# A change to a kernel

A Trainium2 kernel in raw Bass. Each change is traced through the code before it is run; then its result is given, and at the end why.

## The inputs

From the reference program:

~~~python
D_MODEL = 1024
BATCH = 1
SEQ = 256
DEPTH = 2
EPS = 1e-6
MLA_HEADS = 8
MLA_Q_LORA = 256
MLA_KV_LORA = 128
MLA_NOPE = 128
MLA_ROPE = 64
MLA_V = 128
MLA_QK = MLA_NOPE + MLA_ROPE
MLA_IN = MLA_Q_LORA + MLA_KV_LORA + MLA_ROPE
ROPE_THETA = 10000.0
Q_BLOCK = 128
MLSTM_HEADS = 8
MLSTM_V = D_MODEL // MLSTM_HEADS
MLSTM_QK = MLSTM_V // 2
MLSTM_QK_TOT = MLSTM_HEADS * MLSTM_QK
MLSTM_V_TOT = MLSTM_HEADS * MLSTM_V
MLSTM_IN = 2 * MLSTM_QK_TOT + MLSTM_V_TOT + D_MODEL + 2 * MLSTM_HEADS
MLSTM_CHUNK = 64
CONV_W = 4
GATE_CAP = 15.0
D_FF = 7 * D_MODEL // 2
N_EXPERTS = 8
TOP_K = 2
N_EVEN = (DEPTH + 1) // 2
N_ODD = DEPTH // 2
GRID_W = 64
HEAD_DIM = 64
ATT_Q_HEADS = 8
ATT_KV_HEADS = 2
ATT_Q_W = ATT_Q_HEADS * HEAD_DIM
ATT_KV_W = ATT_KV_HEADS * HEAD_DIM
HY_WIDTH = 512
HY_ORDER = 2
HY_BANDS = 16
HY_EMB = 1 + 2 * HY_BANDS
HY_FFN = 64
HY_FAST_DECAY = 0.3
HY_SLOW_DECAY = 1.5
HY_TARGET = 1e-2
GLA_HEADS = 4
GLA_DK = 64
GLA_DV = 128
GLA_RANK = 16
GLA_NORMALIZER = 16.0
def setup_inputs(seed=0):
    out = dict(first_inputs(seed))
    for name, value in second_inputs(seed + 1).items():
        if name != "x":
            out[name + "_2"] = value
    return out
def setup_inputs(seed=0):
    import zlib
    import numpy as np
    out = dict(_drawn_inputs(seed))
    spreads = {}
    factors = {'ln_mix_2': 2.943,
     'attn_qnorm_2': 8.0,
     'attn_knorm_2': 8.0,
     'hy_b1_2': 4.5,
     'hy_b2_2': 3.09,
     'hy_b3_2': 2.774,
     'hy_freq_2': 7.449,
     'gla_b_lr_2': 2.712,
     'gla_onorm_2': 6.929,
     'ln_x_2': 8.0,
     'ln_mem_2': 8.0,
     'x_qnorm_2': 8.0,
     'x_knorm_2': 8.0,
     'ln_mlp_2': 3.54}
    for name, (base, spread) in spreads.items():
        noise = np.random.default_rng([zlib.crc32(name.encode()), seed]).standard_normal(out[name].shape)
        drawn = base * np.exp(spread * noise) if base else spread * noise
        out[name] = jnp.asarray(drawn.astype(out[name].dtype))
    for name, factor in factors.items():
        out[name] = (out[name] * factor).astype(out[name].dtype)
    return out
~~~

## The kernel

This version passes the check below. Parts that the changes do not touch are left out, as marked.

~~~python
import itertools
import math
from contextlib import ExitStack, contextmanager
import numpy as np
import concourse.bass as bass
from concourse import mybir
F32 = mybir.dt.float32
BF16 = mybir.dt.bfloat16
F32R = mybir.dt.float32r
I32 = mybir.dt.int32
U32 = mybir.dt.uint32
ALU = mybir.AluOpType
ACT = mybir.ActivationFunctionType
AX = mybir.AxisListType
P = 128
T = 256
TT = T // P
D = 1024
KD = D // P
# ... lines 20 to 28 left out
def constants():
# ... lines 30 to 66 left out
    tn = tf / (T - 1)
# ... lines 68 to 80 left out
CONST = constants()
# ... lines 82 to 85 left out
        self.loads = loads or [(lambda t: t, ap)]
class Stream:
    def __init__(self):
        self.slabs, self.section = [], []
# ... lines 90 to 112 left out
def program(nc, A, out):
    ctx = ExitStack()
# ... lines 115 to 120 left out
        def vector(self, f):
            f(nc.vector)
# ... lines 123 to 127 left out
    def stage(*names):
        sems = [nc.alloc_semaphore(name=f"{n}_{nc.next_id()}", num=SEM0 + k) for k, n in enumerate(names)]
        yield (Direct(), *sems)
        nc.multi_engine_barrier(compute, sems_to_clear=range(SEM0, SEM0 + len(names)))
        for s in sems:
            nc.release_semaphore(s)
    @contextmanager
    def moe_stage(*names):
        sems = [nc.alloc_semaphore(name=f"{n}_moe", num=SEM0 + 45 + k) for k, n in enumerate(names)]
        with nc.Block() as block:
            yield (block, *sems)
    def sb(c, name, shape, dt=F32):
        return c.enter_context(nc.sbuf_tensor(f"{name}_{nc.next_id()}", shape, dt))
    class Steps:
        def __init__(self, engine, sem):
            self.engine, self.sem, self.n = engine, sem, 0
        def did(self, inst):
            self.n += 1
            inst.then_inc(self.sem, 1)
            return self.n
        def settle(self, n=None):
            self.engine.wait_ge(self.sem, self.n if n is None else n)
    with ctx:
        ctx.enter_context(nc.allow_non_contiguous_dma(reason="small vectors"))
        ps = ctx.enter_context(nc.psum_tensor("ps", [P, 8, 512], F32))
        def pinned(c, name, shape):
            start = -(-nc.sbuf_base // 32) * 32
            whole = sb(c, name, shape)
            low = nc.alloc_sbuf_tensor_at(f"{name}_low_{nc.next_id()}", shape, F32R, offset=start)
            return whole, low
        slots, slots_low = pinned(ctx, "slots", [P, NSLOT, 2048])
        w_hi = sb(ctx, "w_hi", [P, NHI, 2048], F32R)
        xh = sb(ctx, "x_hi", [P, KD, T], F32R)
        xl = sb(ctx, "x_lo", [P, KD, T], F32R)
        x_hi, x_lo = xh, xl
        res = sb(ctx, "res", [P, KD, T])
        K = {}
        ALWAYS = ("eye", "blocks64", "rot32", "rot16", "twice0", "twice1", "causal_add", "later", "gla_keep", "inv_freq")
# ... lines 166 to 172 stand in the diff
        w_hi_done, w_lo_done, w_used, x_in, eye_in, early_in, rows_in, late_in, memory_in, spectra_in, spectra_out, cleared, routed_in = (
# ... lines 174 to 179 stand in the diff
            return x.rearrange("p a n -> p (a n)")
        def wide(x, n):
            return x.unsqueeze(1).broadcast_to([P, n, x.shape[1]])
        stream = Stream()
# ... lines 184 to 186 left out
        def mlp_weights(gate, up, down, width):
            firsts = [w for w in (gate, up) if w is not None]
            def downs(g):
                stream.add(Slab(rows(down[256 * g:256 * (g + 1), :])))
# ... lines 191 to 213 left out
        BEFORE_MOE = len(stream.slabs)
# ... lines 215 to 254 left out
        def split_hi(act, upto, end=None):
# ... lines 256 to 264 left out
        def split_lo(dve, upto, end=None):
# ... lines 266 to 280 left out
        class Source:
            def __init__(self, whole, hi=None, lo=None, gain=None, width=None, rs=None, rcol=None, split=True):
# ... lines 283 to 286 left out
                step = 1 if gain is not None else 2
# ... lines 288 to 290 left out
        def fold_squares(pool, sq, squared, n, folded, done):
            pool.wait_ge(squared, n)
            for half in (4, 2, 1):
                step = pool.tensor_tensor(sq[:, 0:half, :], sq[:, 0:half, :], sq[:, half:2 * half, :], ALU.add)
# ... lines 295 to 300 left out
        def linear(srcs, items, extra=(), pool=None, hooks={}, side_banks=0):
# ... lines 302 to 309 left out
            batches, at = [], {}
# ... lines 311 to 320 left out
            with ExitStack() as c, stage("src_hi_done", "src_lo_done", "squared", "summed", "shifted", "rooted", "inverted", "turned", "columned",
# ... lines 322 to 325 left out
                sq = sb(c, "squares", [P, max(sum(s.kt for s in b) for b in batches), T]) if nn else None
                ms = [sb(c, "mean_square", [P, T]) for s in normed]
# ... lines 328 to 332 left out
                def _(engine):
                    if pool:
                        pool(engine)
                    done = 0
                    for j in range(nn):
                        if fold[j]:
                            done = fold_squares(engine, sq, squared, j + 1, folded, done)
                @block.tensor
                def _(pe):
                    p = 0
                    seen = set()
                    for j, (i, ps_, *_) in enumerate(items):
                        src, s = srcs[i], slabs[j]
                        wh, wl = split_weights(pe, s)
                        for number, (kind, what, width, engine, _out) in enumerate(ps_):
# ... lines 348 to 351 left out
                            tiles = what if kind == "fm" else range(TT)
# ... lines 353 to 465 left out
        def two(b):
            return b.rearrange("p (a n) -> p a n", a=2)
        def copy_to(dst):
            def f(engine, b, more):
                src = b[:, 0:dst.shape[1] * dst.shape[2]].rearrange("p (a n) -> p a n", a=dst.shape[1])
                return nc.vector.tensor_copy(dst, src)
            return f
        def scale_to(dst, rs):
            def f(engine, b, more):
                m = dst.shape[1]
                return nc.vector.tensor_tensor(dst, b[:, 0:m * T].rearrange("p (a n) -> p a n", a=m), wide(rs[:, :], m), ALU.mult)
            return f
        def scale_rows_to(dst, rcol):
            def f(engine, b, more):
                w = dst.shape[2]
                return nc.vector.tensor_tensor(dst, b[:, 0:TT * w].rearrange("p (t n) -> p t n", t=TT), rcol[:, :].unsqueeze(2).broadcast_to([P, TT, w]), ALU.mult)
            return f
        def add_to(dst):
            def f(engine, b, more):
                return nc.vector.tensor_tensor(dst, dst, b.rearrange("p (a n) -> p a n", a=dst.shape[1]), ALU.add)
# ... lines 486 to 492 left out
        def both(*fs):
            def f(engine, more):
                for g in fs:
# ... lines 496 to 503 stand in the diff
            with ExitStack() as c, stage("squared", "summed", "shifted", "rooted", "inverted", "scaled") as \
                    (block, squared, summed, shifted, rooted, inverted, scaled):
                sq = squares or [sb(c, "squares", [P, part[0].shape[1], T]) for part in parts]
                ms = means or [sb(c, "mean_square", [P, len(part[1]), T]) for part in parts]
# ... lines 508 to 514 left out
                def _(act):
                    for i, (src, groups, mat, width, gain, dst) in enumerate(parts):
                        act.activation(sq[i][:, :, :], src, ACT.Square).then_inc(squared, 1)
                    for i in range(len(parts)):
                        act.wait_ge(shifted, i + 1)
                        act.activation(ms[i][:, :, :], ms[i][:, :, :], ACT.Sqrt).then_inc(rooted, 1)
                @block.tensor
                def _(pe):
                    for i, (src, groups, mat, width, gain, dst) in enumerate(parts):
                        pe.wait_ge(squared, i + 1)
# ... lines 525 to 528 left out
                        mm.then_inc(summed, 1)
                @block.vector
                def _(dve):
                    for i, (src, groups, mat, width, gain, dst) in enumerate(parts):
                        g = len(groups)
                        dve.wait_ge(summed, i + 1)
# ... lines 535 to 546 left out
        def transposes(items, needs=None):
# ... lines 548 to 563 left out
                def _(act):
                    for g in range(0, len(items), 2):
                        act.wait_ge(turned, g + 1)
                        dst, b = outs(g)
                        act.activation(dst, b, ACT.Copy).then_inc(act_out, 1)
                @block.vector
                def _(dve):
                    for g in range(1, len(items), 2):
                        dve.wait_ge(turned, g + 1)
                        dst, b = outs(g)
                        dve.tensor_copy(dst, b).then_inc(dve_out, 1)
# ... lines 575 to 578 left out
                def _(pe):
                    for k in range(n):
                        pe.matmul(bank(k)[:, 0:T], rot[:, :], src[:, k, :], start=True, stop=True).then_inc(swapped, 1)
# ... lines 582 to 595 left out
                def _(pe):
                    for i, (m, src, dst) in enumerate(pairs):
                        pe.matmul(bank(i)[:, 0:T], m, src, start=True, stop=True).then_inc(made, 1)
                @block.vector
                def _(dve):
                    for i, (m, src, dst) in enumerate(pairs):
                        dve.wait_ge(made, i + 1)
                        dve.tensor_copy(dst, bank(i)[:, 0:T]).then_inc(outed, 1)
        def attention(heads, scale, causal, qs=None):
# ... lines 605 to 722 left out
        def mlp(src, gated, width, store=False):
# ... lines 724 to 732 left out
            at = {step: i for i, step in enumerate(plan)}
            after_first = {at["first", g, F - 1] + 1: g for g in range(NG)}
            with ExitStack() as c, stage("src_hi_done", "src_lo_done", "squared", "summed", "shifted", "rooted", "inverted",
# ... lines 736 to 738 left out
                sq = sb(c, "squares", [P, KD, T])
# ... lines 740 to 752 left out
                def _(pe):
                    for i, (kind, g, n) in enumerate(plan):
                        if kind == "first" and g >= 2 and n == 0:
                            pe.wait_ge(hidden, g - 1)
                        if kind == "down":
                            pe.wait_ge(hidden_lo_done, g + 1)
# ... lines 759 to 765 stand in the diff
                                for k in range(KD):
                                    if i == 0 and t == 0:
                                        pe.wait_ge(src_lo_done, k + 1)
                                    for q, (ww, xx) in enumerate(((wh, src.hi), (wh, src.lo), (wl, src.hi))):
                                        mm = pe.matmul(first_bank(g, n)[:, t * T:(t + 1) * T], ww[:, k, t * P:(t + 1) * P], xx[:, k, :],
                                                       start=(k == 0 and q == 0), stop=(k == KD - 1 and q == 2))
                            mm.then_inc(w_used, 1)
                        elif store:
# ... lines 774 to 787 left out
                        if i == 0:
                            pe.wait_ge(squared, 1)
                            for k in range(KD):
                                mm = pe.matmul(y_tile(0), ones[:, :], sq[:, k, :], start=(k == 0), stop=(k == KD - 1))
                            mm.then_inc(summed, 1)
# ... lines 793 to 872 left out
        def experts(gate, up, down, routed, after):
            RJ, RB, CB, htm_hi, htm_lo, jobs, row_number, col_number = routed
            W, G, NS, R, KH = 512, 7, 7, 6, 4
# ... lines 876 to 882 left out
            at = {slab: i for i, slab in enumerate(plan)}
            with ExitStack() as c, moe_stage(*[f"landed{s}" for s in range(NS)], "used", "hi_done", "lo_done", "src_hi_done", "src_lo_done",
# ... lines 885 to 899 left out
                Y, GATE, UP, TURN, MISC = (0, 1), (2, 4), (3, 5), 6, 7
# ... lines 901 to 906 left out
                def _(sp):
                    def body(j):
                        e = sp.value_load(jobs[0:1, bass.ds(j, 1)], min_val=0, max_val=NE - 1)
                        gw, uw, dw = (w[:, bass.ds(e, 1)].rearrange("p e k n -> p (e k) n") for w in (gate, up, down))
                        for i, (kind, g, n) in enumerate(plan):
                            sp.wait_ge(used, SLABS * j + i + 1)
                            if kind == "first":
# ... lines 914 to 916 left out
                            sp.dma_start(raw[i % NS].rearrange("p (k n) -> p k n", k=src.shape[1]), src).then_inc(landed[i % NS], 16)
                    sp.wait_ge(used, NS)
                    n = passes(sp, body)
                    for s in range(AHEAD):
                        sp.wait_ge(used, SLABS * n + s + 1)
                        fetch(sp, after + s)
# ... lines 923 to 929 stand in the diff
                            b = bank((GATE, UP)[half][1])
                            for k in range(4 * half, 4 * half + 4):
                                terms = [(t, part) for t in range(TT) for part in (htm_hi, htm_lo)]
# ... lines 933 to 1038 left out
                def _(dve):
# ... lines 1040 to 1054 left out
                    def body(j):
# ... lines 1056 to 1062 left out
                        for i, (kind, g, n) in enumerate(plan):
# ... lines 1064 to 1066 left out
                            dve.tensor_tensor(low[i % NS], raw[i % NS], his[i % R].bitcast(F32), ALU.subtract).then_inc(lo_done, 1)
# ... lines 1068 to 1087 left out
                    dve.memset(hid[:, 1:2], 0.0).then_inc(added, 1)
                    choose(0)
                    source(0)
                    n = passes(dve, body)
# ... lines 1092 to 1120 stand in the diff
                            for t in range(TT):
# ... lines 1122 to 1173 stand in the diff
            with ExitStack() as c:
                fb, pq = (sb(c, n, [P, 2, TT, 512]) for n in ("filters", "combined"))
                ab = sb(c, "sizes", [P, 2, TT, 512])
                F = sb(c, "spectra", [P, 4, 512])
                sc = sb(c, "scale", [P, 512])
                U = [(l, o) for l in range(2) for o in range(2)]
                N = len(U)
                with stage("made", "windowed", "lag0", "mixed", "absd", "added", "summed", "shifted", "inverted", "transformed", "out") as \
                        (block, made, windowed, lag0, mixed, absd, added, summed, shifted, inverted, transformed, outed):
                    @block.tensor
                    def _(pe):
                        def make(i):
                            l, o = U[i]
                            for d in range(2):
                                for t in range(TT):
                                    if i:
                                        pe.wait_ge(windowed, 4 * (i - 1) + 2 * d + t + 1)
                                    pe.matmul(bank(2 * d + t), h2[:, l, t:T:2], w3s[l][:, (2 * o + d) * 512:(2 * o + d + 1) * 512],
                                              start=True, stop=True).then_inc(made, 1)
# ... lines 1193 to 1197 left out
                        pe.wait_ge(*needs)
# ... lines 1199 to 1215 left out
                    def _(dve):
# ... lines 1217 to 1234 left out
                        def scale(i):
                            dve.wait_ge(summed, i + 1)
                            if i:
                                dve.wait_ge(outed, 4 * i)
                            dve.tensor_scalar(sc[:, :], bank(7), EPS, None, ALU.add).then_inc(shifted, 1)
                            dve.wait_ge(shifted, i + 1)
                            dve.reciprocal(sc[:, :], sc[:, :]).then_inc(inverted, 1)
                        def store(i):
                            dve.wait_ge(inverted, i + 1)
                            if i:
                                dve.wait_ge(spectra_out, 16 * i)
                            for n in range(4):
                                dve.wait_ge(transformed, 4 * i + n + 1)
                                dve.tensor_tensor(F[:, n, :], bank(4 + n), sc[:, :], ALU.mult).then_inc(outed, 1)
# ... lines 1249 to 1306 left out
                def _(act):
                    for o in range(2):
                        act.wait_ge(turned, o + 1)
                        act.activation(u[:, 0, :], turn_bank(o, 0), ACT.Copy).then_inc(act_out, 1)
# ... lines 1311 to 1346 left out
        def layer(l):
            hconv = lambda j, k: vector("hy_conv", 36 * l + 12 * j + k)
            skip = lambda o, m: vector("skip", 8 * l + 4 * o + m)
            with ExitStack() as c:
# ... lines 1351 to 1361 left out
                            def f(act, more):
                                act.wait_ge(cleared, 7 + 3 * l)
                                for j in slabs:
                                    act.wait_ge(more["emptied"], j + 1)
                                    for k in (2 * j, 2 * j + 1):
                                        act.activation(hc[:, k, :], hy[:, k, 0:T], ACT.Copy, scale=hconv(0, k)).then_inc(more["first_tap"], 1)
# ... lines 1368 to 1390 left out
                with ExitStack() as c1:
# ... lines 1392 to 1395 left out
                    with ExitStack() as c2:
# ... lines 1397 to 1400 left out
                            def f(act, more):
                                act.activation(og[:, 2 * k:2 * k + 2, :], og[:, 2 * k:2 * k + 2, :], ACT.Silu).then_inc(more["gate_open"], 1)
# ... lines 1403 to 1412 left out
                        with ExitStack() as c3:
                            turn_q, turn_k = sb(c3, "turn_q", [P, P]), sb(c3, "turn_k", [P, P])
                            cos_q, cos_k = sb(c3, "cos_q", [P, T]), sb(c3, "cos_k", [P, T])
                            sq = sb(c3, "squares", [P, 5, T])
# ... lines 1417 to 1422 left out
                                    dve.tensor_scalar(cos_[:, :], axial_cos, vector(g, l), None, ALU.mult).then_inc(more["tables"], 1)
                            def side_square(first, n, evicted):
                                def f(act, more):
                                    act.wait_ge(more["emptied"], evicted)
                                    act.activation(sq[:, first:first + n, :], aq[:, first:first + n, :], ACT.Square).then_inc(more["squared"], 1)
# ... lines 1428 to 1548 left out
                    sq = sb(c1, "square", [P, P])
# ... lines 1550 to 1600 left out
                    def carry(dve, more):
                        dve.wait_ge(more["grown"], 1)
                        st = Steps(dve, more["carried"])
                        for i in range(3):
                            tiles = [(d, p, order[d][i], order[d][i + 1]) for d in range(2) for p in range(2)]
# ... lines 1606 to 1609 left out
                            for d, p, now, nxt in tiles:
                                t, at = 2 * d + p, now * 64 + (63 if d == 0 else 0)
# ... lines 1612 to 1627 left out
                        def f(dve, more):
                            for u in us:
                                dve.wait_ge(more["scored"], u + 1)
                                if u >= 4:
                                    dve.wait_ge(more["out"], u - 3)
                                dve.tensor_tensor(am[:, u % 4, :], bank(4 + u % 2)[:, 0:2 * P], K["gla_keep"][:, :], ALU.mult).then_inc(more["masked"], 1)
# ... lines 1634 to 1653 left out
                        def f(act, more):
                            act.wait_ge(more["out"], 4 * odd + 4)
                            for u in range(4 * odd, 4 * odd + 4):
                                tt, h = U[u]
                                if u:
                                    act.wait_ge(more["squared_o"], u)
                                act.activation(sq[:, :], bank(6 + odd)[:, (2 * tt + h // 2) * P:(2 * tt + h // 2 + 1) * P], ACT.Square, accum_out=stat[:, tt, h:h + 1]).then_inc(more["squared_o"], 1)
# ... lines 1661 to 1705 left out
            with ExitStack() as c:
# ... lines 1707 to 1709 left out
                with ExitStack() as c1:
# ... lines 1711 to 1713 left out
                    sq = sb(c1, "side_squares", [P, 2, 2, T])
                    rk = sb(c1, "root_k", [P, 2, T])
                    gain = sb(c1, "gain_product", [P, 2])
# ... lines 1717 to 1719 left out
                        def f(act, more):
                            act.wait_ge(more["emptied"], slab + 1)
                            if slab >= 2:
                                act.wait_ge(more["side_summed"], slab - 1)
                            act.activation(sq[:, slab % 2], src[:, 2 * h:2 * h + 2, :], ACT.Square).then_inc(more["side_squared"], 1)
# ... lines 1725 to 1758 left out
                        def f(dve, more):
                            dve.wait_ge(more["side_summed"], h + 5)
                            if h >= 2:
                                dve.wait_ge(more["inverted_k"], h - 1)
                            dve.tensor_scalar(rk[:, h % 2, :], bank(7)[:, h % 2 * T:(h % 2 + 1) * T], 1.0 / 256, EPS, ALU.mult, ALU.add).then_inc(more["shifted_k"], 1)
                        return f
                    def side_root_k(h):
                        def f(act, more):
                            act.wait_ge(more["shifted_k"], h + 1)
                            act.activation(rk[:, h % 2, :], rk[:, h % 2, :], ACT.Sqrt).then_inc(more["rooted_k"], 1)
# ... lines 1769 to 1812 left out
        def table(c, names):
            r = 0
            loads = []
# ... lines 1816 to 1847 left out
        def vector(name, i, n=1, rows_=P):
            r = where[name] + i
            return vectors[0:rows_, which[name], r:r + n]
        def gain_of(name, first):
            return lambda k: vector(name, first + k)
        with ExitStack() as c:
# ... lines 1854 to 1887 left out
                    def _(pool):
                        pool.memset(row_table[:, :, :], 0.0).then_inc(cleared, 1)
                        pool.memset(ones[:, :], 1.0).then_inc(set_, 1)
                        pool.memset(zeros[:, :], 0.0).then_inc(set_, 1)
# ... lines 1892 to 1914 left out
                    def _(dve):
                        for g in (1, 3):
                            dve.wait_ge(turned, g + 1)
                            dve.tensor_copy(flat(res[:, 2 * g:2 * g + 2, :]), bank(g)).then_inc(dve_out, 1)
            with ExitStack() as c1:
# ... lines 1920 to 1922 left out
                ang, nn, rr = sb(c1, "ang", [P, 2, T]), sb(c1, "turns", [P, 2, T]), sb(c1, "reduced", [P, 2, T])
                posf = sb(c1, "posf", [P, T])
                def angles(dve, more):
                    st = Steps(dve, more["step"])
# ... lines 1927 to 1931 left out
                def sines(act, more):
                    act.activation(cos[:, :], rr[:, 0, :], ACT.Sin).then_inc(more["sined"], 1)
                    act.activation(sin[:, :], rr[:, 1, :], ACT.Sin).then_inc(more["sined"], 1)
# ... lines 1935 to 1953 left out
                linear([lat_q, lat_kv], items, ("sined",), hooks={("act", 1): sines})
                rotate(rope, 5, K["rot32"], cos[:, :], sin[:, :])
# ... lines 1956 to 1958 left out
                    lo = h % 2 * 64
                    hd.append(([(qn[:, h, :], kn[:, h, :]), (qr[lo:lo + 64, h // 2, :], rope[lo:lo + 64, 4, :])],
                               (lambda kt, m, h=h: vv[:, kt, h * P:(h + 1) * P]), 0, o[:, h:h + 1, :]))
# ... lines 1962 to 1967 stand in the diff
                v = sb(c1, "v", [P, TT, NH, P + 1])
                qk = sb(c1, "qk", [P, 8, T])
                gtm = sb(c1, "gates_by_token", [P, TT, 16])
# ... lines 1971 to 1976 left out
                with ExitStack() as c2:
                    raw = sb(c2, "qk_raw", [P, 8, 3 + T])
# ... lines 1979 to 1988 left out
                        def f(dve, b, more):
                            return dve.tensor_tensor(v[:, :, 2 * k:2 * k + 2, 0:P], b.rearrange("p (t a n) -> p t a n", t=TT, a=2),
                                                     rcol[:, :].unsqueeze(2).unsqueeze(3).broadcast_to([P, TT, 2, P]), ALU.mult)
# ... lines 1992 to 1997 left out
                        def f(act, more):
                            act.activation(og[:, 2 * k:2 * k + 2, :], og[:, 2 * k:2 * k + 2, :], ACT.Sigmoid).then_inc(more["gate_open"], 1)
# ... lines 2000 to 2002 left out
                        def f(act, more):
                            act.wait_ge(cleared, 4)
                            act.wait_ge(more["emptied"], s + 1)
                            for k in (2 * s, 2 * s + 1):
                                act.activation(qk[:, k, :], raw[:, k, 0:T], ACT.Copy, scale=conv_w(0, k)).then_inc(more["tapped"], 1)
# ... lines 2008 to 2021 left out
                        def f(act, more):
                            for k in (2 * s, 2 * s + 1):
                                act.wait_ge(more["convolved"], 6 * s + 4 + k % 2 + 1)
                                act.activation(qk[:, k, :], qk[:, k, :], ACT.Silu, bias=vector("conv_b", k)).then_inc(more["smooth"], 1)
# ... lines 2026 to 2048 left out
                        st = Steps(dve, more["step"])
# ... lines 2050 to 2088 left out
                        def f(act, more):
                            act.wait_ge(more["margin"], 8 * i + 8)
                            act.activation(gt[:, 4 * i:4 * i + 4, :], gt[:, 4 * i:4 * i + 4, :], ACT.Exp, scale=-1.0).then_inc(more["decayed"], 1)
# ... lines 2092 to 2102 left out
                hh = sb(c1, "h", [P, 8, T])
                with ExitStack() as c2:
                    hs = sb(c2, "h_by_token", [P, NH, TT, P])
                    sq = sb(c2, "square", [P, P])
                    sums, den, root = (sb(c2, n, [P, NH, TT]) for n in ("square_sums", "denominator", "root"))
                    with stage("scored", "weighted", "summed", "squared", "step", "rooted", "scaled", "turned", "out") as \
# ... lines 2109 to 2141 left out
                        def _(dve):
# ... lines 2143 to 2148 left out
                            for b in range(6):
                                n = min(3, 2 * NH - 3 * b)
                                dve.wait_ge(squared, 3 * b + n)
# ... lines 2152 to 2159 left out
                            dve.wait_ge(squared, NH * TT)
                            st.did(dve.scalar_tensor_tensor(out=flat(root[:, :, :]), in0=flat(sums[:, :, :]), scalar=1.0 / P, in1=flat(den[:, :, :]),
                                                            op0=ALU.mult, op1=ALU.add)); st.settle()
                            dve.wait_ge(rooted, 1)
                            st.did(dve.reciprocal(flat(root[:, :, :]), flat(root[:, :, :]))); st.settle()
                            for b in range(6):
                                n = min(3, 2 * NH - 3 * b)
                                r = flat(root[:, :, :])[:, 3 * b:3 * b + n]
                                dve.tensor_tensor(hs[:, :, :, :].rearrange("p h t n -> p (h t) n")[:, 3 * b:3 * b + n, :],
                                                  bank(b)[:, 0:n * (P + 1)].rearrange("p (a n) -> p a n", a=n)[:, :, 0:P],
                                                  r.unsqueeze(2).broadcast_to([P, n, P]), ALU.mult).then_inc(scaled, 1)
                            for h in range(NH):
                                dve.wait_ge(turned, h // 2 * 2 + 2)
                                dve.scalar_tensor_tensor(out=hh[:, h, :], in0=turn_bank(h), scalar=vector("head_norm", h),
                                                         in1=og[:, h, :], op0=ALU.mult, op1=ALU.mult).then_inc(outed, 1)
                        @block.scalar
                        def _(act):
                            for i in range(2 * NH):
                                act.wait_ge(summed, bank_full(i // 3))
                                if i:
                                    act.wait_ge(squared, i)
# ... lines 2181 to 2187 stand in the diff
                CB = sb(cm, "share_rows", [P, NJOB, T])
                jobs = sb(cm, "passes", [1, NJOB + 1], I32)
                row_number, col_number = sb(cm, "row_number", [P, CAP]), sb(cm, "col_number", [P, 1])
                htm_hi, htm_lo = sb(cm, "h_hi", [P, TT, D], F32R), sb(cm, "h_lo", [P, TT, D], F32R)
                with ExitStack() as c1:
                    xg, sq = sb(c1, "gained", [P, KD, T]), sb(c1, "squares", [P, KD, T])
# ... lines 2194 to 2196 left out
                    sel_r = sb(c1, "row_select_r", list(CONST["row_select"].shape), F32R)
                    with stage("gained", "squared", "turned", "summed", "scored", "step", "rooted") as (block, gained, squared, turned, summed, scored, step, rooted):
                        @block.scalar
                        def _(act):
                            for k in range(0, KD, 2):
                                act.activation(sq[:, k:k + 2, :], res[:, k:k + 2, :], ACT.Square).then_inc(squared, 1)
                            act.wait_ge(step, 1)
                            act.activation(rcol[:, :], rcol[:, :], ACT.Sqrt).then_inc(rooted, 1)
                        @block.tensor
                        def _(pe):
# ... lines 2207 to 2210 left out
                            pe.wait_ge(squared, KD // 2)
# ... lines 2212 to 2214 left out
                            mm.then_inc(summed, 1)
# ... lines 2216 to 2318 left out
                    with stage("turned", "rows_hi", "rows_lo", "spread", "act_out", "dve_out") as (block, turned, rows_hi, rows_lo, spread_, act_out, dve_out):
# ... lines 2320 to 2323 left out
                        def _(pe):
# ... lines 2325 to 2329 left out
                            for n, (_, terms, i) in enumerate(halves):
# ... lines 2331 to 2333 left out
                                if n >= 6:
                                    pe.wait_ge(dve_out if n % 2 else act_out, (n - 6) // 2 + 1)
# ... lines 2336 to 2341 left out
                        def _(act):
# ... lines 2343 to 2345 left out
                            for n in range(0, len(halves), 2):
                                act.wait_ge(spread_, n + 1)
                                dst, _, i = halves[n]
                                act.activation(flat(dst[:, 2 * i:2 * i + 2, :]), rows_bank(n), ACT.Copy).then_inc(act_out, 1)
                        @block.vector
                        def _(dve):
                            dve.wait_ge(rows_hi, 2)
                            dve.tensor_tensor(c_lo[:, :], bank(1)[0:NJOB, 0:T], c_hi[:, :].bitcast(F32), ALU.subtract).then_inc(rows_lo, 1)
                            for n in range(1, len(halves), 2):
                                dve.wait_ge(spread_, n + 1)
                                dst, _, i = halves[n]
                                dve.tensor_copy(flat(dst[:, 2 * i:2 * i + 2, :]), rows_bank(n)).then_inc(dve_out, 1)
                by_row = [A[n][0].rearrange("e (k p) n -> p e k n", p=P) for n in ("moe_w_gate", "moe_w_up", "moe_w_down")]
                experts(*by_row, (RJ, RB, CB, htm_hi, htm_lo, jobs, row_number, col_number), BEFORE_MOE)
        memT = sb(ctx, "memory", [P, KD, T])
        for name in ("axial_cos", "axial_sin", "gla_sum", "dft", "idft"):
# ... lines 2362 to 2380 stand in the diff
                sp.dma_start(w3s[l][64:65, :], A["hy_b3_2"][l].rearrange("(a n) -> a n", a=1)).then_inc(spectra_in, 16)
                loads += 2
            for name in ("hy_window", "dft"):
                sp.dma_start(K[name][:, :], A["c_" + name]).then_inc(spectra_in, 16)
                loads += 1
            for name in ("axial_cos", "axial_sin", "gla_sum", "idft"):
                sp.dma_start(K[name][:, :], A["c_" + name]).then_inc(spectra_in, 16)
                loads += 1
            sp.wait_ge(cleared, 5)
            for l in range(2):
                for d in range(2):
                    sp.dma_start(wlr_all[16 * d:16 * d + 16, l, d, :], A["gla_w_lr_2"][l, d]).then_inc(spectra_in, 16)
                    loads += 1
                sp.dma_start(wlr_all[32:33, l, :, :], A["gla_b_lr_2"][l:l + 1]).then_inc(spectra_in, 16)
                loads += 1
            for i in range(BEFORE_MOE + AHEAD, len(stream.slabs)):
                fetch(sp, i)
            with stage("cleared_") as (block, cleared_):
# ... lines 2399 to 2405 stand in the diff
            layer(l)
REDUCE_STEPS = 6
def reduce_angle(dve, st, ang, turns, out):
# ... lines 2409 to 2411 left out
    c2 = float(np.float32(two_pi - c1))
    c2 = float(np.float32(np.round(c2 * 2 ** 20) / 2 ** 20))
    c3 = two_pi - c1 - c2
    st.did(dve.tensor_scalar(turns, ang, 1.0 / two_pi, magic, ALU.mult, ALU.add)); st.settle()
    st.did(dve.tensor_scalar(turns, turns, magic, None, ALU.subtract)); st.settle()
    st.did(dve.scalar_tensor_tensor(out=out, in0=turns, scalar=-c1, in1=ang, op0=ALU.mult, op1=ALU.add)); st.settle()
    st.did(dve.scalar_tensor_tensor(out=out, in0=turns, scalar=-c2, in1=out, op0=ALU.mult, op1=ALU.add)); st.settle()
    st.did(dve.scalar_tensor_tensor(out=out, in0=turns, scalar=-c3, in1=out, op0=ALU.mult, op1=ALU.add)); st.settle()
# ... lines 2420 to 2424 left out
    arrays, A = {}, {}
# ... lines 2426 to 2428 left out
        A[name] = nc.dram_tensor(f"in_{name}_dram", a.shape, mybir.dt.from_np(a.dtype), kind="ExternalInput").ap()
# ... lines 2430 to 2433 left out
~~~

## The check

Each version is built for the chip and then run in the instruction-level simulator with its race detector on. The run must end, and the outputs must be finite and agree with the reference within bounds. A version can fail by a data race, a semaphore race, a deadlock, NaN or inf, wrong values, a read of memory that it has not written, or a refusal by the build. The simulator fills memory that was never written with NaN and refuses most reads of bytes that still belong to an earlier tile.

## Change 1, to the kernel above

~~~diff
--- before.py
+++ after.py
@@ -166,7 +166,7 @@
         for name in ALWAYS:
             K[name] = sb(ctx, name, list(CONST[name].shape))
         ones = sb(ctx, "ones", [P, P])
-        zeros = sb(ctx, "zeros", [P, 512], BF16)
+        zeros = sb(ctx, "zeros", [P, 256], BF16)
         junk = sb(ctx, "junk", [P, 8])
         eye = K["eye"]
         landed = [nc.alloc_semaphore(name=f"slab_landed{s}", num=100 + s) for s in range(NSLOT)]
@@ -174,6 +174,8 @@
             nc.alloc_semaphore(name=n, num=107 + k) for k, n in enumerate((
                 "w_hi_done", "w_lo_done", "w_used", "x_in", "eye_in", "early_in", "rows_in", "late_in", "memory_in", "spectra_in", "spectra_out",
                 "cleared", "routed_in")))
+        hidden_out = nc.alloc_semaphore(name="hidden_out", num=121)
+        hidden_dram = nc.dram_tensor("filter_hidden", (64, 2 * T), F32).ap()
         def bank(b):
             return ps[:, b, :]
         def flat(x):
@@ -496,8 +498,8 @@
                     g(engine, more)
             return f
         def keep_busy(pe, n):
-            for _ in range(n):
-                pe.matmul(bank(7), zeros[:, 0:P], zeros[:, :], start=True, stop=True)
+            for _ in range(2 * n):
+                pe.matmul(bank(7)[:, 0:T], zeros[:, 0:P], zeros[:, :], start=True, stop=True)
         def residual():
             return pairs_of(0, [add_to(res[:, k:k + 2, :]) for k in range(0, KD, 2)])
         def rmsnorm(parts, squares=None, means=None):
@@ -759,7 +761,7 @@
                             if g == 0:
                                 pe.wait_ge(shifted, 1)
                                 for b in range(4):
-                                    pe.matmul(bank(b), zeros[:, 0:P], zeros[:, :], start=True, stop=True)
+                                    pe.matmul(two(bank(b)), zeros[:, 0:P], wide(zeros[:, :], 2), start=True, stop=True)
                         wh, wl = split_weights(pe, slabs[i])
                         if kind == "first":
                             for t in range(2):
@@ -923,7 +925,7 @@
                 @block.tensor
                 def _(pe):
                     for h in range(2):
-                        mm = pe.matmul(bank(Y[h]), zeros[:, 0:P], zeros[:, :], start=True, stop=True)
+                        mm = pe.matmul(two(bank(Y[h])), zeros[:, 0:P], wide(zeros[:, :], 2), start=True, stop=True)
                     mm.then_inc(used, NS)
                     def gather():
                         for half in range(2):
@@ -1092,29 +1094,19 @@
                     empty(n)
                     for g in range(4):
                         add(n, g)
-        def opening(m_tm, w1s, w2s, h2, needs):
-            hb = [(vector("hy_b1", l, 1, 64), vector("hy_b2", l, 1, 64)) for l in range(2)]
-            hf = [(vector("hy_freq", 2 * l, 1, 64), vector("hy_freq", 2 * l + 1, 1, 64)) for l in range(2)]
+        def opening(m_tm):
             gain = gain_of("final_norm", 0)
-            R = REDUCE_STEPS + 2
-            with ExitStack() as c, stage("squared", "summed", "shifted", "rooted", "inverted", "scaled", "turned", "act_out", "dve_out", "made", "step", "sined", "one") as \
-                    (block, squared, summed, shifted, rooted, inverted, scaled, turned, act_out, dve_out, made, step, sined, one):
+            with ExitStack() as c, stage("squared", "summed", "shifted", "rooted", "inverted", "scaled", "turned", "act_out", "dve_out") as \
+                    (block, squared, summed, shifted, rooted, inverted, scaled, turned, act_out, dve_out):
                 sq = sb(c, "squares", [P, KD, T])
                 ms = sb(c, "mean_square", [P, T])
-                an, tn, rr = (sb(c, n, [64, 2, T]) for n in ("angle", "turns", "reduced"))
-                @block.gpsimd
-                def _(pool):
-                    pool.memset(h2[64:65, :, :], 1.0).then_inc(one, 1)
                 @block.tensor
                 def _(pe):
-                    pe.wait_ge(squared, 1)
-                    for k in range(KD):
-                        mm = pe.matmul(bank(0)[:, 0:T], ones[:, :], sq[:, k, :], start=(k == 0), stop=(k == KD - 1))
+                    for h in range(2):
+                        pe.wait_ge(squared, h + 1)
+                        for k in range(4 * h, 4 * h + 4):
+                            mm = pe.matmul(bank(0)[:, 0:T], ones[:, :], sq[:, k, :], start=(k == 0), stop=(k == KD - 1))
                     mm.then_inc(summed, 1)
-                    pe.wait_ge(*needs)
-                    for l in range(2):
-                        mm = pe.matmul(bank(1)[0:64, l * T:(l + 1) * T], w1s[:, l, :], K["hy_pos"][:, :], start=True, stop=True)
-                    mm.then_inc(made, 1)
                     pe.wait_ge(memory_in, 16)
                     for g in range(KD // 2):
                         for kk in range(2):
@@ -1122,52 +1114,71 @@
                                 k = 2 * g + kk
                                 mm = pe.transpose(bank(4 + g)[:, kk * T + t * P:kk * T + (t + 1) * P], m_tm[:, t, k * P:(k + 1) * P], eye[:, :])
                         mm.then_inc(turned, 1)
-                    pe.wait_ge(sined, 1)
-                    for l in range(2):
-                        mm = pe.matmul(bank(2)[0:64, l * T:(l + 1) * T], w2s[:, l, :], h2[0:64, l, :], start=True, stop=True)
-                    mm.then_inc(made, 1)
                 @block.vector
                 def _(dve):
-                    st = Steps(dve, step)
-                    def angle(j):
-                        dve.wait_ge(made, j + 1)
-                        for l in range(2):
-                            st.did(dve.tensor_scalar(an[:, l, :], bank(1 + j)[0:64, l * T:(l + 1) * T], hb[l][j], hf[l][j], ALU.add, ALU.mult))
-                        st.settle()
-                        if j:
-                            dve.wait_ge(sined, 1)
-                        reduce_angle(dve, st, flat(an[:, :, :]), flat(tn[:, :, :]), flat(rr[:, :, :]))
-                    def scale(k):
-                        dve.scalar_tensor_tensor(out=res[:, k, :], in0=res[:, k, :], scalar=gain(k), in1=ms[:, :], op0=ALU.mult, op1=ALU.mult).then_inc(scaled, 1)
                     dve.wait_ge(summed, 1)
                     dve.tensor_scalar(ms[:, :], bank(0)[:, 0:T], 1.0 / D, EPS, ALU.mult, ALU.add).then_inc(shifted, 1)
-                    angle(0)
                     split_lo(dve, BEFORE_MOE, len(stream.slabs))
                     dve.wait_ge(rooted, 1)
                     dve.reciprocal(ms[:, :], ms[:, :]).then_inc(inverted, 1)
                     for g in (1, 3):
                         dve.wait_ge(turned, g + 1)
                         dve.tensor_copy(flat(memT[:, 2 * g:2 * g + 2, :]), bank(4 + g)).then_inc(dve_out, 1)
-                    angle(1)
                     dve.wait_ge(inverted, 1)
                     for k in range(KD):
-                        scale(k)
-                    split_lo(dve, BEFORE_MOE + 1, len(stream.slabs))
+                        dve.scalar_tensor_tensor(out=res[:, k, :], in0=res[:, k, :], scalar=gain(k), in1=ms[:, :], op0=ALU.mult, op1=ALU.mult).then_inc(scaled, 1)
                 @block.scalar
                 def _(act):
-                    act.activation(sq[:, :, :], res[:, :, :], ACT.Square).then_inc(squared, 1)
-                    split_hi(act, BEFORE_MOE, len(stream.slabs))
+                    for h in range(2):
+                        act.activation(sq[:, 4 * h:4 * h + 4, :], res[:, 4 * h:4 * h + 4, :], ACT.Square).then_inc(squared, 1)
                     act.wait_ge(shifted, 1)
                     act.activation(ms[:, :], ms[:, :], ACT.Sqrt).then_inc(rooted, 1)
-                    act.wait_ge(step, R)
-                    act.activation(h2[0:64, :, :], rr[:, :, :], ACT.Sin).then_inc(sined, 1)
+                    split_hi(act, BEFORE_MOE, len(stream.slabs))
                     for g in (0, 2):
                         act.wait_ge(turned, g + 1)
                         act.activation(flat(memT[:, 2 * g:2 * g + 2, :]), bank(4 + g), ACT.Copy).then_inc(act_out, 1)
-                    split_hi(act, BEFORE_MOE + 1, len(stream.slabs))
-                    act.wait_ge(made, 2)
-                    act.wait_ge(step, 2 * R)
-                    act.activation(h2[0:64, :, :], rr[:, :, :], ACT.Sin).then_inc(sined, 1)
+        def sine_layers(w1s, w2s, at, h2, tiles):
+            an, tn, rr = tiles
+            hb = [(vector("hy_b1", l, 1, 64), vector("hy_b2", l, 1, 64)) for l in range(2)]
+            hf = [(vector("hy_freq", 2 * l, 1, 64), vector("hy_freq", 2 * l + 1, 1, 64)) for l in range(2)]
+            R = REDUCE_STEPS + 2
+            def tables(act, more):
+                act.dma_start(at[:, :], A["c_hy_pos"]).then_inc(more["tables_in"], 16)
+                for l in range(2):
+                    act.dma_start(w1s[:, l, :], A["hy_w1_2"][l]).then_inc(more["tables_in"], 16)
+                    act.dma_start(w2s[:, l, :], A["hy_w2_2"][l]).then_inc(more["tables_in"], 16)
+            def first(pe, more):
+                pe.wait_ge(more["tables_in"], 16 * 5)
+                for l in range(2):
+                    mm = pe.matmul(bank(7)[0:64, l * T:(l + 1) * T], w1s[:, l, :], at[:, :], start=True, stop=True)
+                mm.then_inc(more["made"], 1)
+            def second(pe, more):
+                pe.wait_ge(more["sined"], 1)
+                for l in range(2):
+                    mm = pe.matmul(bank(7)[0:64, l * T:(l + 1) * T], w2s[:, l, :], h2[0:64, l, :], start=True, stop=True)
+                mm.then_inc(more["made"], 1)
+            def angle(j):
+                def f(dve, more):
+                    st = Steps(dve, more["step"])
+                    st.n = j * R
+                    dve.wait_ge(more["made"], j + 1)
+                    for l in range(2):
+                        st.did(dve.tensor_scalar(an[:, l, :], bank(7)[0:64, l * T:(l + 1) * T], hb[l][j], hf[l][j], ALU.add, ALU.mult))
+                    st.settle()
+                    if j:
+                        dve.wait_ge(more["sined"], 1)
+                    reduce_angle(dve, st, flat(an[:, :, :]), flat(tn[:, :, :]), flat(rr[:, :, :]))
+                return f
+            def sine(j):
+                def f(act, more):
+                    act.wait_ge(more["step"], (j + 1) * R)
+                    act.activation(h2[0:64, :, :], rr[:, :, :], ACT.Sin).then_inc(more["sined"], 1)
+                return f
+            def store(act, more):
+                sine(1)(act, more)
+                act.wait_ge(more["sined"], 2)
+                act.dma_start(hidden_dram, flat(h2[0:64, :, :])).then_inc(hidden_out, 16)
+            return {("act", 0): tables, ("pe", 0): first, ("dve", 1): angle(0), ("act", 2): sine(0), ("pe", 2): second, ("dve", 3): angle(1), ("act", 4): store}
         def spectra(h2, w3s, needs):
             dft = K["dft"][:, :].rearrange("p (t s k) -> p t s k", t=TT, s=2)
             win = K["hy_window"][:, :].rearrange("p (t n) -> p t n", t=TT)
@@ -1962,6 +1973,7 @@
                 attention(hd, 192 ** -0.5, True)
                 linear([Source(o[:, :, :])], residual())
             mlp(Source(res[:, :, :], gain=gain_of("norm_ffn", 0)), True, 3584)
+            h2 = sb(c, "filter_hidden", [64, 2, T])
             with ExitStack() as c1:
                 NH = 8
                 og = sb(c1, "out_gate", [P, 8, T])
@@ -2181,7 +2193,10 @@
                                 act.activation(sq[:, :], block_of(i, P), ACT.Square, accum_out=sums[:, i // 2, i % 2:i % 2 + 1]).then_inc(squared, 1)
                             act.wait_ge(step, 11)
                             act.activation(flat(root[:, :, :]), flat(root[:, :, :]), ACT.Sqrt).then_inc(rooted, 1)
-                linear([Source(hh[:, :, :])], residual())
+                with ExitStack() as c2:
+                    w1s, w2s, at = sb(c2, "hy_w1", [33, 2, 64]), sb(c2, "hy_w2", [64, 2, 64]), sb(c2, "hy_pos", list(CONST["hy_pos"].shape))
+                    tiles = [sb(c2, n, [64, 2, T]) for n in ("angle", "turns", "reduced")]
+                    linear([Source(hh[:, :, :])], residual(), ("tables_in", "made", "step", "sined"), hooks=sine_layers(w1s, w2s, at, h2, tiles), side_banks=1)
             with ExitStack() as cm:
                 RJ = sb(cm, "rank_by_pass", [P, TT, NJOB])
                 RB = sb(cm, "rank_rows", [P, NJOB, T])
@@ -2362,19 +2377,15 @@
             K[name] = sb(ctx, name, list(CONST[name].shape))
         wlr_all = sb(ctx, "w_lr", [33, 2, 2, 256])
         with ExitStack() as c:
-            w1s, w2s = sb(c, "hy_w1", [33, 2, 64]), sb(c, "hy_w2", [64, 2, 64])
             w3s = [sb(c, "hy_w3", [65, 2048]) for _ in range(2)]
-            for name in ("hy_pos", "hy_window"):
-                K[name] = sb(c, name, list(CONST[name].shape))
+            K["hy_window"] = sb(c, "hy_window", list(CONST["hy_window"].shape))
+            h2 = sb(c, "filter_hidden", [65, 2, T])
             sp = nc.sync
-            h2 = sb(c, "filter_hidden", [65, 2, T])
+            sp.wait_ge(hidden_out, 16)
+            sp.dma_start(flat(h2[0:64, :, :]), hidden_dram).then_inc(spectra_in, 16)
             cm = ExitStack()
             m_tm = sb(cm, "m_tm", [P, TT, D])
-            first_loads, loads = 5, 0
-            sp.dma_start(K["hy_pos"][:, :], A["c_hy_pos"]).then_inc(x_in, 16)
-            for l in range(2):
-                sp.dma_start(w1s[:, l, :], A["hy_w1_2"][l]).then_inc(x_in, 16)
-                sp.dma_start(w2s[:, l, :], A["hy_w2_2"][l]).then_inc(x_in, 16)
+            loads = 1
             sp.dma_start(m_tm[:, :, :], A["mem_2"][0].rearrange("(t p) d -> p t d", p=P)).then_inc(memory_in, 16)
             for l in range(2):
                 sp.dma_start(w3s[l][0:64, :], A["hy_w3_2"][l]).then_inc(spectra_in, 16)
@@ -2399,7 +2410,8 @@
                 @block.gpsimd
                 def _(pool):
                     pool.memset(wlr_all[:, :, :, :], 0.0).then_inc(cleared, 1)
-            opening(m_tm, w1s, w2s, h2, (x_in, 32 + 16 * first_loads))
+                    pool.memset(h2[64:65, :, :], 1.0)
+            opening(m_tm)
             cm.close()
             spectra(h2, w3s, (spectra_in, 16 * loads))
         for l in range(2):
~~~

### Trace

1. Hunks in order.
- `zeros` shrinks from 512 to 256 BF16 columns.
- `hidden_out` (semaphore 121) and the DRAM tensor `filter_hidden` (64 x 512) appear.
- `keep_busy` issues 2n matmuls into `bank(7)[:, 0:T]`.
- `mlp` and `experts` clear whole banks through `wide(zeros[:, :], 2)`.
- `opening` loses the sine network; its squares go in halves, and one `split_hi`/`split_lo` pair goes.
- `sine_layers` is new: hooks on act, pe and dve, using bank 7, `tables_in`, `made`, `step`, `sined`.
- A [64, 2, T] `h2` is put in `c`; the mLSTM output `linear` gets the hooks and `side_banks=1`.
- The later part reloads `h2` from DRAM on sp, and pool sets row 64.

2. Zeros. The stationary `zeros[:, 0:P]` is 128 columns, still inside 256. The moving operand `wide(zeros[:, :], 2)` is [128, 2, 256] with a zero step in the middle dim, 512 columns in all; the output `two(bank(b))` is [128, 2, 256], one 2 KiB bank. Partitions still come from dim 0, as the Trainium skill requires. `start=True` clears and sets the bits of all 512 columns, as the later accumulating matmuls of `mlp` expect. `keep_busy` covers 256 columns per matmul with matching shapes. Closed.

3. Semaphore numbers. Thirteen names from 107 give 107 to 119; 121 is outside them. `SEM0` is in left-out lines, so a collision with a stage semaphore cannot be shown.

4. `opening`, order on each engine. ACT: two squares, wait `shifted` 1, Sqrt, `split_hi`, copies. PE: wait `squared` 1 for k=0..3, `squared` 2 for k=4..7, then `summed`. DVE: wait `summed`, `shifted`, `split_lo`, wait `rooted`. Could `split_lo` wait on ACT while ACT waits on DVE? ACT needs only `shifted`, which DVE raised before `split_lo`, so ACT reaches `split_hi`. The PE transposes wait for `memory_in` only. No cycle. The removed second pair of splits (`BEFORE_MOE + 1`) was lookahead; the split bodies are left out, but no PE instruction in `opening` reads split weights.

5. `sine_layers`, first trip. `tables` issues 1 + 2*2 = 5 DMAs of +16 each; `first` waits 80, the full total, so none can be still in flight. The operands are w1s [33, 64] and at [33, 256], output 64 partitions by 256 columns for l=0 and l=1, together all of bank 7. DVE `angle(0)` waits `made` 1, does two steps, settles at 2, then six steps of `reduce_angle`: `step` ends at 8 = R. ACT `sine(0)` waits 8 and writes `h2`, `sined` = 1.

6. Second trip. `second` waits `sined` 1, so bank 7 was read by DVE before it is overwritten: DVE read, `step` 8, `sined` 1, PE write. `made` = 2. `angle(1)` sets `st.n` = 8, settles at 10, waits `sined` 1 before `rr` is overwritten, ends at 16. `sine(1)` waits 16; DVE got there only after `made` 2, so PE had finished reading `h2`. `store` waits `sined` 2 on its own engine before the DMA. Each buffer reuse has a wait.

7. Hook order: could it hang? PE hook 2 waits ACT hook 2, which waits DVE hook 1, which waits PE hook 0, which waits ACT hook 0. DVE hook 3 waits PE hook 2; ACT hook 4 waits DVE hook 3. The indices never increase along the waits, and at equal indices only PE waits on ACT, so no cycle shows among the hooks. `residual()` gives 4 items, 0 to 3, so index 4 must be an after-the-last hook. Whether `linear` calls it is in left-out lines; if it did not, `hidden_out` would never rise. The printed lines do not settle this.

8. Bank 7 inside `linear`. `side_banks=1` is an existing parameter, and `side_shift`-style code in the other layer already reads `bank(7)` from hooks. Batch bank assignment and any `keep_busy` call there are left out.

9. Inputs of the hooks. `vector("hy_b1", ...)` and `hy_freq` are now read in the mLSTM layer, much earlier than before. `row_table` is cleared and the vectors of `conv_b` and `head_norm` are made in the opening stages, and both are read from `vectors` in the same layer. Whether the hy rows are filled in the same stage is left out. w1s, w2s and `at` are filled by DMA before `first`; their bytes come from the earlier `c2`, whose stage ended with a barrier.

10. DRAM handoff. The write finishes with `hidden_out` 16; sp waits 16 and then loads `h2[0:64]`, counted by `loads = 1`, so PE's `16 * loads` in `spectra` includes it. Shapes are 64 x 512 on both sides. Row 64 is written by pool in the `cleared_` stage, without an increment. Does PE see it? The stage's closing `multi_engine_barrier` lies between, and this barrier also has to order the increments that it clears. Partition 64 is disjoint from the DMA's 0 to 63.

11. Reuse of the old `h2` bytes. The store DMA is not waited for by the compute engines; `c` closes after the experts and later tiles may take those bytes. The sp loads, and `memT` through `memory_in`, come after `hidden_out`. ACT's `squares` and pool's `memset(wlr_all)` do not. `memT` (8 KiB), `axial_cos` and `axial_sin` (1 KiB each), `gla_sum`, and `dft` and `idft` (2*2*256*4 = 4 KiB each) already put `wlr_all` at least 18 KiB above the base of `c`, and `squares` comes far above. Old `h2` would have to lie that deep in `c`, with the large tiles in `c1`. The allocations at the start of `c` are left out, so an overlap is not shown.

12. `x_in` loses its five extra increments together with the only printed wait that counted them. Space grows by 2 KiB in `c` less 512 B from `zeros`; the total cannot be formed.

13. Weighing: every printed chain closes. The riskiest new access is the store of `h2` to DRAM with its later reload, closed by `sp.wait_ge(hidden_out, 16)`. The remaining doubts are the reuse by `wlr_all`, hook index 4 and space, in that order, none shown by a line. The forecast is a pass, with a data race as the first alternative.

Verdict before the run: it passes the check (chance of passing: 68 in 100).

### Result

The version passed the check. It also gave the right result on a Trainium2 chip.

## Why change 1 passed

A near version deadlocked:

~~~text
DeadlockException: Deadlock detected!
simulate(): machine quiescent with 21 timeline(s) still parked — deadlock:
  core 0 I-7944: parked on SemWait { wait: SyncWait { sync_type: semaphore, id: 117, ant_name: Some("spectra_out"), wait_mode: sem_ge_imm, wait_value: Some(16), wait_reg: None }, receive_overhead_ns: 0 }
  core 0 I-8338: parked on SemWait { wait: SyncWait { sync_type: semaphore, id: 107, ant_name: Some("w_hi_done"), wait_mode: sem_ge_imm, wait_value: Some(69), wait_reg: None }, receive_overhead_ns: 7 }
[cut]
~~~

From that version to this one:

~~~diff
--- before.py
+++ after.py
@@ -1117,7 +1117,7 @@
                 @block.vector
                 def _(dve):
-                    split_lo(dve, BEFORE_MOE, len(stream.slabs))
                     dve.wait_ge(summed, 1)
                     dve.tensor_scalar(ms[:, :], bank(0)[:, 0:T], 1.0 / D, EPS, ALU.mult, ALU.add).then_inc(shifted, 1)
+                    split_lo(dve, BEFORE_MOE, len(stream.slabs))
                     dve.wait_ge(rooted, 1)
                     dve.reciprocal(ms[:, :], ms[:, :]).then_inc(inverted, 1)
~~~

The easiest place to break is the order of the weight split in `opening`. ACT runs `act.wait_ge(shifted, 1)` and the Sqrt before `split_hi(act, BEFORE_MOE, len(stream.slabs))`. `shifted` is raised by DVE's `tensor_scalar`, after `dve.wait_ge(summed, 1)`. In the passing version that instruction stands before `split_lo(dve, BEFORE_MOE, len(stream.slabs))`. So DVE raises `shifted` without needing ACT's split, ACT reaches `split_hi`, and `split_lo` can then be served.

The near version put `split_lo` first. DVE would then wait for the high halves, while ACT waited for a `shifted` that only DVE's next instructions could raise: a cycle.

The message lists a wait for `w_hi_done` at 69, which fits DVE parked in `split_lo`; the bodies of both splits are left out, so this is likely. It also lists a `spectra_out` wait at 16, likely a follower of the same stall, since no spectrum is computed before `opening` ends. ACT's wait on `shifted` is not in the printed part of the list. The rule comes from the code: each engine's waits stand in program order, so an increment another engine needs must precede any wait on what that engine does only after receiving it.

The trace in hindsight. The forecast was right, and step 4 decided it: "ACT needs only `shifted`, which DVE raised before `split_lo`". That is the order in which the near version differs. Step 13 ranked the DRAM reload as riskiest, not this.



The run leaves no fault from hook index 4 in step 7, the semaphore numbers in step 3, bank 7 in step 8, the hy rows in step 9 or the space in step 12. It shows no race for the reuse in step 11. Steps 3, 4, 7, 8, 9, 11 and 12 met left-out lines; the size of `dft` in step 11 was inferred.

To carry over. When a change moves weight splits or waits on two engines that signal each other, list each engine's waits and increments in order, and check that the increment one engine needs stands before any wait that depends on that engine's later work.
